# A change to a kernel

A Trainium2 kernel in raw Bass. Each change is traced through the code before it is run; then its result is given, and at the end why.

## The inputs

From the reference program:

~~~python
D_MODEL = 2048
BATCH = 1
SEQ = 256
DEPTH = 2
EXPAND = 2
W_MIX = EXPAND * D_MODEL
W_CONV = W_MIX // 2
CONV_GROUPS = 16
CONV_WIDTH = 3
N_RET_HEADS = 8
W_RET = W_MIX - W_CONV
RET_DV = W_RET // N_RET_HEADS
RET_DK = RET_DV // 2
W_QK = N_RET_HEADS * RET_DK
RET_CHUNK = 128
ROPE_THETA = 10000.0
NORM_EPS = 1e-6
W_IN_SPLITS = (W_CONV, W_CONV, W_CONV, W_CONV, W_QK, W_QK, W_RET, W_RET)
W_IN_TOTAL = sum(W_IN_SPLITS)
kernel_name = "hybrid_shortconv_retention_parallel_heads"
_drawn_inputs = setup_inputs
def setup_inputs(seed: int = 0) -> dict:
    key = jax.random.key(seed)
    ks = jax.random.split(key, 12)
    f32 = jnp.float32
    x = jax.random.normal(ks[0], (BATCH, SEQ, D_MODEL), f32)
    c = jax.random.normal(ks[1], (BATCH, D_MODEL), f32)
    offset = jax.random.randint(ks[2], (BATCH, 1), 0, 1024, dtype=jnp.int32)
    positions = jnp.arange(SEQ, dtype=jnp.int32)[None, :] + offset
    norm_pre = 1.0 + 0.05 * jax.random.normal(ks[3], (DEPTH, D_MODEL), f32)
    norm_post = 1.0 + 0.05 * jax.random.normal(ks[4], (DEPTH, D_MODEL), f32)
    w_ada = 0.1 * D_MODEL ** -0.5 * jax.random.normal(ks[5], (DEPTH, D_MODEL, 3 * D_MODEL), f32)
    b_ada = 0.01 * jax.random.normal(ks[6], (DEPTH, 3 * D_MODEL), f32)
    w_in = D_MODEL ** -0.5 * jax.random.normal(ks[7], (DEPTH, D_MODEL, W_IN_TOTAL), f32)
    conv_w = CONV_WIDTH ** -0.5 * jax.random.normal(ks[8], (DEPTH, CONV_WIDTH, W_CONV), f32)
    gn_gain = 1.0 + 0.05 * jax.random.normal(ks[9], (DEPTH, W_RET), f32)
    w_out = W_MIX ** -0.5 * jax.random.normal(ks[10], (DEPTH, W_MIX, D_MODEL), f32)
    return {"x": x, "c": c, "positions": positions, "norm_pre": norm_pre, "norm_post": norm_post,
            "w_ada": w_ada, "b_ada": b_ada, "w_in": w_in, "conv_w": conv_w,
            "gn_gain": gn_gain, "w_out": w_out}
def setup_inputs(seed=0):
    import zlib
    import numpy as np
    out = dict(_drawn_inputs(seed))
    spreads = {}
    factors = {'norm_pre': 6.423, 'norm_post': 8.0, 'b_ada': 3.971, 'gn_gain': 200.0}
    for name, (base, spread) in spreads.items():
        noise = np.random.default_rng([zlib.crc32(name.encode()), seed]).standard_normal(out[name].shape)
        drawn = base * np.exp(spread * noise) if base else spread * noise
        out[name] = __import__('jax').numpy.asarray(drawn.astype(out[name].dtype))
    for name, factor in factors.items():
        out[name] = (out[name] * factor).astype(out[name].dtype)
    return out
~~~

## The kernel

This version passes the check below. Parts that the changes do not touch are left out, as marked.

~~~python
import math
from collections import namedtuple
from contextlib import ExitStack
from itertools import chain
import numpy as np
import concourse.bass as bass
from concourse import mybir
F32 = mybir.dt.float32
F32R = mybir.dt.float32r
I32 = mybir.dt.int32
ALU = mybir.AluOpType
ACT = mybir.ActivationFunctionType
P = 128
D = 2048
S = 256
LAYERS = 2
KT = D // P
NT = S // P
# ... lines 19 to 23 left out
CONV_K = 3
# ... lines 25 to 29 left out
BLK = 512
TILES = BLK // P
CK = 4
GROUPS = KT // CK
TURNS = 4
NB = D // BLK
# ... lines 36 to 39 left out
QK, VV, GR, GC, UU, GG, GB = range(7)
BLOCKS = 7
BLOCK_COL = {VV: COL_V, GR: COL_GR, GC: COL_GC, UU: COL_U, GG: COL_G, GB: COL_GB}
OUT_ORDER = (0, 1, 2, 4, 5, 6, 7, 3)
PRM_B, PRM_PRE, PRM_GN, PRM_C, PRM_CW = 0, 96, 128, 160, 176
PRM = 272
FRONT_GROUPS = ((0, 2), (2, 2), (4, 4), (8, 4), (12, 4))
LAST_GROUP = len(FRONT_GROUPS) - 1
Chunk = namedtuple("Chunk", "out l j b g q first last k0 halves")
def chunk_table():
    table, q = [], 0
    for g, (k0, tiles) in enumerate(FRONT_GROUPS):
# ... lines 52 to 54 left out
    for l in range(LAYERS):
        for j in range(1 if l == 0 else 0, TURNS):
# ... lines 57 to 68 left out
FRONT = len(FRONT_GROUPS) * BLOCKS
# ... lines 70 to 79 left out
COLUMNS = [(0, g, None) for g in range(len(FRONT_GROUPS))] + [(1, g, i) for i in range(NT) for g in range(2)]
# ... lines 81 to 83 left out
FRONT_AFTER += [0] * BLOCKS
FRONT_CHUNKS = [(2 * g + part, kc) for g, (_, tiles) in enumerate(FRONT_GROUPS) for part in range(2)
                for kc in range(tiles)]
FRONT_FIRST = 2 * FRONT_GROUPS[0][1]
FRONT_BLOCKS = 2 * len(FRONT_GROUPS)
FRONT_SHARED = 6
FRONT_ROW = {1: 2, 4: 3, 8: 4, 11: 5, 15: 6, 18: 7, 22: 8, 25: 9}
# ... lines 91 to 103 stand in the diff
def steps(t):
    return FIRST if t == 0 else USUAL
ADA = [(part, g) for g in range(GROUPS) for part in (1, 0)]
ADA_CHUNKS = [[base(t) + s for s in at] for t, at in (
    (1, (11, 13, 15, 17)), (1, (20, 22, 23, 25)), (2, (0, 1, 2, 4)), (2, (7, 8, 10, 12)),
    (2, (15, 16, 18, 19)), (2, (22, 23, 25, 26)), (3, (2, 4, 7, 8)), (3, (12, 13, 15, 16)))]
ADA_SUM = [base(t) + s for t, s in ((1, 18), (1, 26), (2, 5), (2, 12), (2, 20), (2, 27), (3, 10), (3, 18))]
GATE_CHUNKS, GATE_SUM, GATE_AT = (0, 2, 4, 5), 6, 7
def front_after(n):
    at = FRONT_FIRST + sum(FRONT_AFTER[:n])
# ... lines 114 to 121 left out
def load_table():
    table = [("front", k, kc) for k, kc in FRONT_CHUNKS[:FRONT_FIRST]]
    for n, c in enumerate(CH):
        for m, at in enumerate(ADA_CHUNKS):
            if n in at:
                table.append(("ada", m, at.index(n)))
        if c.out and c.g in GATE_CHUNKS:
            table.append(("gate", NB * c.l + c.j, GATE_CHUNKS.index(c.g)))
# ... lines 130 to 138 left out
        at = [0] * SLOTS
# ... lines 140 to 144 left out
def build(nc, x, c, positions, norm_pre, norm_post, w_ada, b_ada, w_in, conv_w, gn_gain, w_out,
          consts, decay, out):
    ctx = ExitStack()
    with ctx:
        top = [-(-nc.sbuf_base // 64) * 64]
        def place(name, shape, dt=F32, at=None):
            offset = top[0] if at is None else at
            t = nc.alloc_sbuf_tensor_at(name, shape, dt, offset=offset)
            if at is None:
                size = 4
                for n in shape[1:]:
                    size *= n
                top[0] += -(-size // 32) * 32
            return t, offset
        def sb(name, shape, dt=F32):
            return place(name, shape, dt)[0]
        def sem(name):
            return ctx.enter_context(nc.semaphore(name))
        H, at_h = place("H", [P, KT, 2 * S], F32R)
        YC, at_yc = place("YC", [P, KT, 2 * S], F32R)
        YR, at_yr = place("YR", [P, KT, 2 * S], F32R)
        xt = sb("xt", [P, NT, D])
        stage = sb("stage", [P, SLOTS, CK, BLK])
        w_hi = sb("w_hi", [P, RING, 2, BLK], F32R)
        w_lo = sb("w_lo", [P, RING, 2, BLK], F32R)
        R1, R2, R3 = (sb(f"R{i}", [P, 4, S]) for i in (1, 2, 3))
        R4, at_r4 = place("R4", [P, 4, S])
        v_sb = sb("v_sb", [P, NT, BLK])
        dec = sb("dec", [P, 2, S])
        cos_t = sb("cos_t", [P, NT, HALF])
        sin_t = sb("sin_t", [P, NT, HALF])
        acc = sb("acc", [P, BLK])
        acc2 = sb("acc2", [P, BLK])
# ... lines 178 to 180 left out
        prm = sb("prm", [P, PRM])
        mod = sb("mod", [P, LAYERS, 2 * KT])
        ga = sb("ga", [P, LAYERS, KT])
        c_sum = sb("c_sum", [P, CK])
        c_silu = sb("c_silu", [P, KT])
# ... lines 186 to 193 left out
        mhalf = sb("mhalf", [P, 4])
        pos_i = sb("pos_i", [P, NT], I32)
        pos_f = sb("pos_f", [P, NT])
        assert top[0] <= nc.sbuf_usable_end, top
        rows, _ = place("rows", [P, 2, D], F32, at_h)
        og, _ = place("og", [P, NT, D], F32, at_h + 4 * 2 * D)
        part, _ = place("part", [P, BLOCKS, NT, BLK], F32, at_yc)
# ... lines 201 to 206 stand in the diff
        def tok(t):
            return wide(t).rearrange("p (i n) -> p i n", i=NT)
        def psum(name):
            return ctx.enter_context(nc.psum_tensor(name, [P, NT, BLK], F32))
        Z = [psum("Z0"), psum("Z1")]
        A, B = psum("A"), psum("B")
        def four(t):
            return t[:, :, :].rearrange("p a (q s) -> p (a q) s", q=2)
# ... lines 215 to 235 left out
        s_ga = sem("scale_gain_done")
# ... lines 237 to 256 left out
        s_p = sem("p_done")
        s_in = sem("inner_done")
        s_mv = sem("head_stats_done")
        s_rs = sem("head_rstd_done")
        s_yn = sem("heads_normalised")
        s_sgr = sem("silu_gr_done")
        s_mult = sem("heads_gated")
        s_tr = sem("heads_transposed")
# ... lines 265 to 272 stand in the diff
        s_trg = sem("conv_gate_transposed")
        s_ym = sem("yconv_done")
        s_yhi = sem("yconv_hi_done")
        s_ylo = sem("yconv_split")
        s_o0 = sem("out_first_tile")
        s_sq = sem("o_squared")
        s_og = sem("o_gated")
# ... lines 280 to 284 left out
        class Chain:
            def __init__(self, eng, s):
                self.eng, self.s, self.n = eng, s, 0
            def then(self, ins):
                ins.then_inc(self.s, 1)
                self.n += 1
            def wait(self):
                self.eng.wait_ge(self.s, self.n)
# ... lines 293 to 298 left out
        def taken(t, b):
            if t == 0:
                return {QK: (s_zc, 1), GR: (s_sgr, 1), UU: (s_cu, 1), GG: (s_sg, 1), GB: (s_gate, 1)}[b]
            return z_free(CH[base(t) + 4 * b].q)
        def fin(b):
            return (LAST_GROUP - 1) * BLOCKS + b + 1
        def front_tile(k, kc):
            i = PLACE["front", k, kc] % SLOTS
            cols = P * FRONT_GROUPS[k // 2][1]
            tile = front_stage[:, i, :, :].rearrange("p a n -> p (a n)").rearrange("p (a n) -> p a n", n=cols)
            return tile, s_fstage[i], STAGED["front", k, kc]
        def front_rows_of(k, kc):
            rows = CK * CK // FRONT_GROUPS[k // 2][1]
            return rows * kc, rows
        def front_acc(k):
            return acc if k % 2 == 0 else acc2
        def xt_bank(l, g):
            return A if l and g % 2 else B
# ... lines 317 to 320 left out
        def gc_buf(t):
            return part[:, GC, :, :] if t == 0 else tok(R3)
        def cu_buf(t):
            return part[:, UU, :, :] if t == 0 else tok(R2)
        def sg_buf(t):
            return part[:, GG, :, :] if t == 0 else tok(R3)
        def gate_buf(t):
            return part[:, GB, :, :] if t == 0 else tok(R2)
        def sgr_buf(t):
            return part[:, GR, :, :] if t == 0 else tok(R2)
        def yn_buf(t):
            return part[:, QK, :, :] if t == 0 else tok(R1)
# ... lines 333 to 340 stand in the diff
            if n == NEXT:
                return next_hi[:, h, :, :], next_lo[:, h, :, :]
            u = RING_NO[n, h] % RING
            return w_hi[:, u, :, :], w_lo[:, u, :, :]
        def w_free(n, h):
            if n == NEXT:
                return HALVES[AT_OUT[0, NB - 1, OUT_ORDER.index(GROUPS + 1)] + 1]
# ... lines 348 to 353 left out
        def tokens(i):
            return slice(0, S) if i is None else slice(i * P, (i + 1) * P)
# ... lines 356 to 360 left out
        def _(sp):
# ... lines 362 to 365 left out
            for what in LOADS:
# ... lines 367 to 369 left out
                if i >= SLOTS:
# ... lines 371 to 375 left out
                    else:
                        before = sum(a in ("ada", "gate") for a, _, _ in ring[:i - SLOTS])
                        sp.wait_ge(s_adac, before + 1)
                dst = stage[:, slot, :, :]
                if kind == "front":
                    k0, tiles = FRONT_GROUPS[n // 2]
# ... lines 382 to 385 left out
                elif kind == "ada":
                    part_, g = ADA[n]
                    col = part_ * D + g * BLK
                    sp.dma_start(dst, rows_of(w_ada[1, :, :], kc)[:, :, col:col + BLK]).then_inc(s_stage[slot], 16)
                elif kind == "gate":
                    col = 2 * D + (n % NB) * BLK
                    sp.dma_start(dst, rows_of(w_ada[n // NB, :, :], kc)[:, :, col:col + BLK])\
                        .then_inc(s_stage[slot], 16)
                else:
                    ch = CH[n]
                    if ch.out:
                        src = rows_of(w_out[ch.l, :, :], OUT_ORDER[ch.g])[:, :, ch.j * BLK:(ch.j + 1) * BLK]
                        sp.dma_start(dst, src).then_inc(s_stage[slot], 16)
                    else:
                        tiles = 2 * ch.halves
                        src = w_in[ch.l, ch.k0 * P:(ch.k0 + tiles) * P, :].rearrange("(a p) n -> p a n", p=P)
                        if ch.b == QK:
                            for part_ in range(2):
                                col = COL_Q + part_ * W_QK + ch.j * 2 * DK
                                sp.dma_start(dst[:, 0:tiles, part_ * 2 * DK:(part_ + 1) * 2 * DK],
                                             src[:, :, col:col + 2 * DK]).then_inc(s_stage[slot], 16)
                        else:
                            col = BLOCK_COL[ch.b] + ch.j * BLK
                            sp.dma_start(dst[:, 0:tiles, :], src[:, :, col:col + BLK]).then_inc(s_stage[slot], 16)
                    if n == 4:
                        sp.dma_start(dec[:, :, :], decay[0, :, :, :]).then_inc(s_dec, 16)
                    for t in turn_of(n):
                        if n - base(t) == steps(t).p + 6 and t < ALL_TURNS - 1:
                            sp.wait_ge(s_p, t + 1)
                            sp.dma_start(dec[:, :, :], decay[(t + 1) % TURNS, :, :, :]).then_inc(s_dec, 16)
# ... lines 416 to 422 left out
        def _(act):
            N = nc.scalar
            def cast(n, h):
# ... lines 426 to 429 left out
                N.copy(w_bufs(n, h)[0], stage[:, slot_of(n), 2 * h:2 * h + 2, :]).then_inc(s_hi, 1)
            def h_unit(l, g, half, i):
                group = g if l else max(m for m, (k0, _) in enumerate(FRONT_GROUPS) if k0 <= 4 * g + 2 * half)
                act.wait_ge(s_ga, len(FRONT_GROUPS) * l + group + 1)
# ... lines 434 to 437 left out
                for t in unit_tiles(half):
                    k = 4 * g + t
                    src = xt_bank(l, g)[:, :, t * P:(t + 1) * P]
                    dst = tmp_buf(g)[:, t, :].rearrange("p (i n) -> p i n", i=NT)
                    if i is not None:
                        src, dst = src[:, i, :], dst[:, i, :]
                    ins = N.activation(dst, src, ACT.Identity, bias=mod[:, l, k:k + 1], scale=ga[:, l, k:k + 1])
# ... lines 445 to 448 left out
            def square(l, nb, i):
# ... lines 450 to 456 left out
                N.activation(tok(R3)[:, i, :], zz[:, i, :], ACT.Square,
# ... lines 458 to 461 left out
            def x_squares(i):
                for piece in range(2):
                    act.wait_ge(s_xn, 2 * i + piece + 1)
                    junk = wide((R2, R4)[piece]) if i == 0 else part[:, piece, :, :].rearrange("p a s -> p (a s)")
                    N.activation(junk, xt[:, i, piece * D // 2:(piece + 1) * D // 2], ACT.Square,
# ... lines 467 to 469 left out
            for l in range(LAYERS):
# ... lines 471 to 476 left out
                act.dma_start(R1[48 * l:48 * l + 48, 2, 0:P],
                              conv_w[l, :, :].rearrange("k (r q) -> (k r) q", q=P)).then_inc(s_par, 16)
# ... lines 479 to 483 left out
            N.activation(c_cols[:, :, 0], prm[:, PRM_C:PRM_C + KT], ACT.Silu).then_inc(s_cs, 1)
            N.activation(c_silu[:, :], prm[:, PRM_C:PRM_C + KT], ACT.Silu).then_inc(s_cs, 1)
            act.wait_ge(s_x, 32)
            for i in range(NT):
                N.activation(part[:, 2 * i:2 * i + 2, :, :].rearrange("p a b c -> p (a b c)"), xt[:, i, :], ACT.Square,
                             accum_out=xsq[:, i, 0:1]).then_inc(s_xsq, 1)
            h_full(0, *FRONT_GROUPS[0])
            for n, ch in enumerate(CH):
                cast(n, 0)
                if n - SPILL < BLOCKS and n >= SPILL:
                    m = n - SPILL
                    act.wait_ge(s_pe, HALVES[m + 1])
                    N.copy(part[:, m, :, :], Z[m % 2][:, :, :]).then_inc(s_part, 1)
                if n == AT_IN[0, 0, 0, 2]:
                    act.wait_ge(s_ang, 1)
                    N.activation(sin_t[:, :, :], wide(R2)[:, 0:NT * HALF], ACT.Sin).then_inc(s_sin, 1)
                    N.activation(cos_t[:, :, :], wide(R2)[:, 0:NT * HALF], ACT.Sin, scale=0.5).then_inc(s_sin, 1)
# ... lines 501 to 505 left out
                if ch.out and ch.j == 0 and ch.g == 2:
                    act.wait_ge(s_pe, HALVES[AT_OUT[ch.l, 0, 0]])
                    gate_bias = b_ada[ch.l, 2 * D:3 * D]
                    act.dma_start(rows[:, 0, :], gate_bias.partition_broadcast(P)).then_inc(s_rows, 16)
                    act.dma_start(rows[:, 1, :], norm_post[ch.l, :].partition_broadcast(P)).then_inc(s_rows, 16)
# ... lines 511 to 518 left out
                if n < FRONT and ch.b == BLOCKS - 1 and ch.g < LAST_GROUP:
                    h_full(0, *FRONT_GROUPS[ch.g + 1])
# ... lines 521 to 524 left out
                for t in turn_of(n):
                    at, s = steps(t), n - base(t)
                    if s == at.qkt:
                        act.wait_ge(s_trq, t + 1)
                        if t == 0:
                            act.wait_ge(s_h, group_units(0, GROUPS - 1))
                        else:
                            act.wait_ge(*taken(t - 1, GB))
                        N.copy(R3[:, :, :], four(B)).then_inc(s_qkt, 1)
# ... lines 534 to 539 stand in the diff
                            act.wait_ge(s_fin, fin(GR))
                        else:
                            act.wait_ge(s_pe, z_done(t, GR))
                            act.wait_ge(s_rope, t + 1)
                        N.activation(sgr_buf(t), z_of(t, GR), ACT.Silu).then_inc(taken(t, GR)[0], 1)
                    if s == at.yn:
                        act.wait_ge(s_rs, t + 1)
                        act.wait_ge(s_trq, t + 1)
                        for q in range(4):
                            h, i = divmod(q, 2)
# ... lines 550 to 555 stand in the diff
                            k = 4 * (t % TURNS) + e
                            gain = prm[:, PRM_GN + KT * (t // TURNS) + k:PRM_GN + KT * (t // TURNS) + k + 1]
                            ins = N.activation(YR[:, k, 0:S], four(A)[:, e, :], ACT.Copy, scale=gain)
                        ins.then_inc(s_yrhi, 1)
                    if s == at.gcopy and t > 0:
# ... lines 561 to 575 stand in the diff
                        else:
                            act.wait_ge(s_pe, z_done(t, GG))
# ... lines 578 to 585 stand in the diff
            V = nc.vector
            me = Chain(dve, s_vd)
            def low(n, h):
                hi, lo = w_bufs(n, h)
                dve.wait_ge(s_hi, HALVES[n] + h + 1)
                V.tensor_tensor(lo, stage[:, slot_of(n), 2 * h:2 * h + 2, :], hi.bitcast(F32), ALU.subtract)\
                    .then_inc(s_lo, 1)
            def ada_chunk(what, kc, count):
# ... lines 594 to 602 left out
                for a in range(CK):
                    k = CK * kc + a
                    w = stage[:, i % SLOTS, a, :]
                    if k == 0:
                        ins = V.tensor_scalar(acc[:, :], w, c_silu[:, k:k + 1], None, ALU.mult)
                    else:
                        ins = V.scalar_tensor_tensor(acc[:, :], w, c_silu[:, k:k + 1], acc[:, :],
                                                     ALU.mult, ALU.add)
                    if a < CK - 1:
                        me.then(ins)
                        me.wait()
                    else:
                        ins.then_inc(s_adac, 1)
            def mods(k, l, part_, k0, tiles, bank):
                dve.wait_ge(s_sum, k + 1)
                cols = slice(part_ * KT + k0, part_ * KT + k0 + tiles)
                me.then(V.tensor_reduce(c_sum[:, 0:tiles], bank[:, 0:P * tiles].rearrange("p (t r) -> p t r", r=P),
                                        mybir.AxisListType.X, ALU.add))
                me.wait()
                V.tensor_tensor(mod[:, l, cols], c_sum[:, 0:tiles],
                                prm[:, PRM_B + 48 * l + cols.start:PRM_B + 48 * l + cols.stop], ALU.add)\
                    .then_inc(s_mod, 1)
            def gains(l, k0, tiles, count):
                dve.wait_ge(s_mod, count)
                V.scalar_tensor_tensor(ga[:, l, k0:k0 + tiles], mod[:, l, KT + k0:KT + k0 + tiles], 1.0,
                                       prm[:, PRM_PRE + KT * l + k0:PRM_PRE + KT * l + k0 + tiles],
                                       ALU.add, ALU.mult).then_inc(s_ga, 1)
            def h_split(l, g, half, i=None):
                k, lo = unit_tiles(half), tokens(i)
                tmp = tmp_buf(g)[:, k.start:k.stop, lo]
                k, hi = slice(4 * g + k.start, 4 * g + k.stop), slice(S + lo.start, S + lo.stop)
                unit = UNIT[l, g, half, i]
                dve.wait_ge(s_tmp, unit + 1)
                V.tensor_copy(H[:, k, lo], tmp).then_inc(s_hhi, 1)
                dve.wait_ge(s_hhi, unit + 1)
                V.tensor_tensor(H[:, k, hi], tmp, H[:, k, lo].bitcast(F32), ALU.subtract).then_inc(s_h, 1)
            def variance(src, col):
                var = var2[:, col:col + 1]
                me.then(V.tensor_reduce(var, src, mybir.AxisListType.X, ALU.add))
                me.wait()
                V.tensor_scalar(var, var, 1.0 / D, EPS, ALU.mult, ALU.add).then_inc(s_var, 1)
            def diagonal(i):
                V.tensor_scalar(diag[:, i, :], ident[:, 0:P], rs2[:, NT + i:NT + i + 1], None, ALU.mult)\
                    .then_inc(s_diag, 1)
            def gated(l, nb, i):
# ... lines 648 to 651 left out
                V.tensor_tensor(og[:, i, nb * BLK:(nb + 1) * BLK], zz[:, i, :], wide(R1)[:, 0:BLK], ALU.mult)\
                    .then_inc(s_og if i == 0 else z_free(CH[AT_OUT[l, nb, 0]].q)[0], 1)
            def gate_row(l, nb):
                dve.wait_ge(s_rows, 32 * (l + 1))
                dve.wait_ge(s_gsum, NB * l + nb + 1)
                cols = slice(nb * BLK, (nb + 1) * BLK)
                me.then(V.tensor_tensor(wide(R1)[:, 0:BLK], B[:, 0, :], rows[:, 0, cols], ALU.add))
                me.wait()
                V.tensor_tensor(wide(R1)[:, 0:BLK], wide(R1)[:, 0:BLK], rows[:, 1, cols], ALU.mult)\
# ... lines 661 to 664 left out
            def x_new(l, i, piece):
                if piece == 0:
                    dve.wait_ge(s_pow, 2 + 2 * i if l == 0 else 6 + i)
                    if i == 0:
                        dve.wait_ge(s_og, NB * (l + 1))
                    else:
                        dve.wait_ge(*z_free(CH[AT_OUT[l, NB - 1, 0]].q))
                cols = slice(piece * D // 2, (piece + 1) * D // 2)
                V.scalar_tensor_tensor(xt[:, i, cols], og[:, i, cols], rs2[:, i:i + 1], xt[:, i, cols],
                                       ALU.mult, ALU.add).then_inc(s_xn, 1)
# ... lines 675 to 680 stand in the diff
                sums = front_acc(k)[:, 0:P * FRONT_GROUPS[k // 2][1]]
                dve.wait_ge(sem_, value)
                if kc == 1:
                    dve.wait_ge(s_sum, k - 1)
                for a in range(rows_):
                    c_a = c_silu[:, at + a:at + a + 1]
                    if (kc, a) == (1, 0):
                        ins = V.tensor_scalar(sums, tile[:, a, :], c_a, None, ALU.mult)
                    else:
                        me.wait()
                        ins = V.scalar_tensor_tensor(sums, tile[:, a, :], c_a, sums, ALU.mult, ALU.add)
                    me.then(ins)
                me.wait()
                dve.sem_inc(s_fv, 1)
            def front_row(k):
                cols = slice(0, P * FRONT_GROUPS[k // 2][1])
                dve.wait_ge(s_front, front_done(k, front_last(k)))
                if k < FRONT_SHARED:
                    if k > 1:
                        dve.wait_ge(s_sum, k - 1)
                    V.tensor_copy(front_acc(k)[:, cols], A[:, k % 2, cols]).then_inc(s_row, 1)
                else:
                    V.tensor_tensor(front_acc(k)[:, cols], A[:, k % 2, cols], front_acc(k)[:, cols], ALU.add)\
                        .then_inc(s_row, 1)
            def front_mods(k):
                mods(k, 0, 1 - k % 2, *FRONT_GROUPS[k // 2], A[:, k % 2, :])
                if k % 2:
                    gains(0, *FRONT_GROUPS[k // 2], k + 1)
            V.memset(ones[:, :], 1.0).then_inc(s_ones, 1)
            V.memset(c_cols[:, :, :], 0.0).then_inc(s_ones, 1)
            for i, (col, n) in enumerate(((PRM_PRE, 80), (PRM_B, 96), (PRM_CW, 96))):
                dve.wait_ge(s_tp, i + 1)
                V.tensor_copy(prm[:, col:col + n], (Z[0], Z[0], Z[1])[i][:, i % 2, 0:n]).then_inc(s_prm, 1)
            dve.wait_ge(s_prm, 3)
            dve.wait_ge(s_xsq, 2)
            V.tensor_scalar(var2[:, NT:2 * NT], xsq[:, :, 0], 1.0 / D, EPS, ALU.mult, ALU.add).then_inc(s_var, 1)
# ... lines 717 to 725 left out
            for n, ch in enumerate(CH):
                low(n, 0)
                for m in range(BLOCKS, FRONT):
# ... lines 729 to 736 left out
                    dst = v_sb[:, :, :] if (was.g, was.b) == (LAST_GROUP, VV) else part[:, was.b, :, :]
                    V.tensor_tensor(dst, Z[m % 2][:, :, :], part[:, was.b, :, :], ALU.add).then_inc(s_fin, 1)
# ... lines 739 to 766 left out
                if n < FRONT and ch.g < LAST_GROUP:
                    if ch.b == BLOCKS - 1:
                        k0, tiles = FRONT_GROUPS[ch.g + 1]
# ... lines 770 to 774 left out
                for m, at_n in enumerate(ADA_SUM):
# ... lines 776 to 779 left out
                    if n == at_n + 2:
                        part_, g = ADA[m]
                        mods(FRONT_BLOCKS + m, 1, part_, CK * g, CK, A[:, 0, :])
                        if m % 2:
                            gains(1, CK * g, CK, FRONT_BLOCKS + m + 1)
                if ch.out and ch.g in GATE_CHUNKS:
                    kc = GATE_CHUNKS.index(ch.g)
                    ada_chunk(("gate", NB * ch.l + ch.j, kc), kc, ada_seen)
# ... lines 788 to 793 left out
                for t in turn_of(n):
                    at, s = steps(t), n - base(t)
                    if s == at.rope:
                        every = [tab[:, :, :].rearrange("p i (o f) -> p i o f", o=1).broadcast_to([P, NT, 8, HALF])
                                 for tab in (cos_t, sin_t)]
                        z = z_of(t, QK).rearrange("p i (o f) -> p i o f", f=HALF)
                        r1, r2 = (tok(r).rearrange("p i (o f) -> p i o f", f=HALF) for r in (R1, R2))
# ... lines 801 to 804 left out
                        else:
                            dve.wait_ge(s_pe, z_done(t, QK))
                            dve.wait_ge(s_trg if t > 1 else s_trq, t)
                        V.tensor_tensor(r1, z, every[0], ALU.mult)
                        V.tensor_tensor(r2, z, every[1], ALU.mult).then_inc(taken(t, QK)[0], 1)
                    if s == at.radd:
                        r1, r2 = (wide(r).rearrange("p (o e f) -> p o e f", e=2, f=HALF) for r in (R1, R2))
                        dve.wait_ge(*taken(t, QK))
                        V.tensor_tensor(r1[:, :, 0, :], r1[:, :, 0, :], r2[:, :, 1, :], ALU.subtract)
                        V.tensor_tensor(r1[:, :, 1, :], r1[:, :, 1, :], r2[:, :, 0, :], ALU.add).then_inc(s_rope, 1)
                    if s == at.p:
                        dve.wait_ge(s_sc, t + 1)
                        dve.wait_ge(s_dec, 16 * (t + 1))
                        if t == 1:
                            dve.wait_ge(s_in, 1)
                        for h in range(2):
                            V.tensor_tensor(p_buf(t)[:, h, 0:S], A[:, h, 0:S], dec[:, h, :], ALU.mult)
                            ins = V.tensor_tensor(p_buf(t)[:, h, S:S + P], A[:, h, S:S + P], dec[:, h, 0:P], ALU.mult)
                        ins.then_inc(s_p, 1)
                    if s == at.stats:
                        dve.wait_ge(s_in, t + 1)
                        for q in range(4):
                            me.then(V.bn_stats(stats[:, q, :], B[:, q // 2, (q % 2) * DV:(q % 2 + 1) * DV]))
                        me.wait()
                        if t:
                            dve.wait_ge(s_rs, t)
                        for q in range(4):
                            ins = V.bn_aggr(mv[:, q, :], stats[:, q, :])
                        ins.then_inc(s_mv, 1)
                    if s == at.mult:
                        dve.wait_ge(s_yn, t + 1)
                        dve.wait_ge(*taken(t, GR))
                        V.tensor_tensor(yn_buf(t), yn_buf(t), sgr_buf(t), ALU.mult).then_inc(s_mult, 1)
                    if s == at.yrlo:
                        dve.wait_ge(s_yrhi, t + 1)
                        for e in range(TILES):
                            k = 4 * (t % TURNS) + e
                            gain = prm[:, PRM_GN + KT * (t // TURNS) + k:PRM_GN + KT * (t // TURNS) + k + 1]
                            ins = V.scalar_tensor_tensor(YR[:, k, S:2 * S], four(A)[:, e, :], gain,
                                                         YR[:, k, 0:S].bitcast(F32), ALU.mult, ALU.subtract)
                        ins.then_inc(s_yrlo, 1)
                    if s == at.cu:
                        if t == 0:
                            dve.wait_ge(s_fin, fin(UU))
                        else:
# ... lines 850 to 883 stand in the diff
                for piece in range(2):
                    x_new(1, i, piece)
        @block.gpsimd
        def _(pool):
            G = nc.gpsimd
            me = Chain(pool, s_pd)
            def step(ins):
                me.then(ins)
                me.wait()
            def rstd(k, cols):
                pool.wait_ge(s_var, k)
                G.tensor_tensor(rs2[:, cols], var2[:, cols], mhalf[:, cols], ALU.pow).then_inc(s_pow, 1)
            step(G.memset(mhalf[:, :], -0.5))
# ... lines 897 to 900 left out
            step(G.tensor_copy(pos_f[:, :], pos_i[:, :]))
            for i in range(NT):
                step(G.tensor_scalar(ang[:, i * HALF:(i + 1) * HALF], ident[:, P:P + HALF], pos_f[:, i:i + 1], None,
                                     ALU.mult))
# ... lines 905 to 909 left out
            for scale in (2.0 ** 20, 2.0 ** 10, 1.0):
                step(G.tensor_scalar(m, ang, 1.0 / (turn * scale), None, ALU.mult))
                step(G.tensor_scalar(m, m, whole, None, ALU.add))
                step(G.tensor_scalar(m, m, whole, None, ALU.subtract))
                for piece in (c1, c2, c3):
                    step(G.tensor_scalar(u, m, piece * scale, None, ALU.mult))
                    step(G.tensor_tensor(ang, ang, u, ALU.subtract))
            edge = float(np.nextafter(np.float32(math.pi), np.float32(0)))
            step(G.tensor_scalar(ang, ang, edge, None, ALU.min))
            step(G.tensor_scalar(ang, ang, -edge, None, ALU.max))
            pool.sem_inc(s_ang, 1)
            pool.wait_ge(s_sin, 2)
            half_angle = cos_t[:, :, :]
# ... lines 923 to 930 stand in the diff
                me.wait()
                me.then(G.tensor_tensor(rs4[:, :], rs4[:, :], mhalf[:, :], ALU.pow))
                me.then(G.tensor_scalar(nb4[:, :], mv[:, :, 0], -1.0, None, ALU.mult))
                me.wait()
                G.tensor_tensor(nb4[:, :], nb4[:, :], rs4[:, :], ALU.mult).then_inc(s_rs, 1)
                if t == TURNS - 1:
                    for i in range(NT):
# ... lines 938 to 942 left out
        def _(pe):
# ... lines 944 to 955 left out
            def products(n, h, i):
                ch = CH[n]
                z = Z[ch.q % 2]
                for a in (2 * h, 2 * h + 1):
                    k = ch.k0 + a
                    if ch.out:
                        y, k = (YC, k) if k < KT else (YR, k - KT)
                    else:
                        y = H
                    hh, hl = y[:, k, i * P:(i + 1) * P], y[:, k, S + i * P:S + (i + 1) * P]
# ... lines 966 to 992 left out
            def front_chunk(k, kc):
# ... lines 994 to 998 left out
                for a in range(rows_):
                    col = COL * (a % CK)
                    ins = T.matmul(A[col:col + COL, k % 2, 0:P * FRONT_GROUPS[k // 2][1]], c_cols[:, at + a, :],
# ... lines 1002 to 1004 left out
            def over_partitions(bank, src=acc, tiles=TILES):
# ... lines 1006 to 1008 left out
            def front_sum(k):
                pe.wait_ge(s_row, k + 1)
                over_partitions(A[:, k % 2, :], front_acc(k), FRONT_GROUPS[k // 2][1])
            def x_columns(l, g, tile=None):
                k0, tiles = (CK * g, CK) if l else FRONT_GROUPS[g]
# ... lines 1014 to 1019 left out
            def turned(dst, src):
                for e in range(4):
                    for i in range(NT):
                        ins = T.transpose(dst[:, e, i * P:(i + 1) * P], src[:, i, e * P:(e + 1) * P], I)
                return ins
# ... lines 1025 to 1036 left out
            for n, ch in enumerate(CH):
# ... lines 1038 to 1044 left out
                if n not in chain(*BY_TILES):
                    z_wait(n)
                    for h in range(ch.halves):
# ... lines 1048 to 1050 left out
                        if ch.out and ch.j == 0 and h == 0:
                            g = OUT_ORDER[ch.g]
                            pe.wait_ge(s_ylo if g < GROUPS else s_yrlo, TURNS * ch.l + g % GROUPS + 1)
# ... lines 1054 to 1059 left out
                if n < FRONT and ch.g < LAST_GROUP:
                    if ch.b == 1:
                        pe.wait_ge(s_tmp, FRONT_GROUPS[ch.g + 1][0] // 2)
                        x_columns(0, ch.g + 1)
                if n in FRONT_SUM:
                    front_sum(FRONT_SUM[n])
                if n == NEXT + 1:
                    pe.wait_ge(s_tmp, group_units(1, 1))
                    x_columns(1, 3)
                for m, at_n in enumerate(ADA_SUM):
                    if n == at_n:
                        pe.wait_ge(s_adac, GROUPS * (m + 1))
# ... lines 1072 to 1078 stand in the diff
                            pe.wait_ge(s_yrlo, t + 1)
                        over_partitions(A[:, 0, :])
                if ch.out and ch.g == GATE_SUM:
                    m = NB * ch.l + ch.j
                    pe.wait_ge(s_adac, GROUPS * (len(ADA) + m + 1))
                    pe.wait_ge(s_cv, TURNS * (ch.l + 1))
                    if m:
                        pe.wait_ge(s_gp, m)
                    T.matmul(B[:, 0, :], ones[:, :], acc[:, :], start=True, stop=True).then_inc(s_gsum, 1)
                for t in turn_of(n):
                    at, s = steps(t), n - base(t)
                    if s == at.trq:
                        pe.wait_ge(s_rope, t + 1)
# ... lines 1092 to 1106 stand in the diff
                            T.matmul(A[:, h, 0:S], k[:, 0:P], q, start=True, stop=True)
                            ins = T.matmul(A[:, h, S:S + P], k[:, P:S], q[:, P:S], start=True, stop=True)
                        ins.then_inc(s_sc, 1)
                    if s == at.inner:
                        pe.wait_ge(s_p, t + 1)
                        if t == 0:
                            pe.wait_ge(s_fin, fin(VV))
                        else:
                            pe.wait_ge(*taken(t, VV))
                        for h in range(2):
                            v0, v1 = (v_sb[:, i, h * DV:(h + 1) * DV] for i in range(NT))
                            p = p_buf(t)
                            T.matmul(B[:, h, 0:DV], p[:, h, 0:P], v0, start=True, stop=True)
                            T.matmul(B[:, h, DV:2 * DV], p[:, h, P:2 * P], v0, start=True, stop=False)
                            ins = T.matmul(B[:, h, DV:2 * DV], p[:, h, 2 * P:3 * P], v1, start=False, stop=True)
                        ins.then_inc(s_in, 1)
                    if s == at.tr:
                        pe.wait_ge(s_mult, t + 1)
                        pe.wait_ge(s_p, t + 1 if t else 2)
                        pe.wait_ge(s_mod, FRONT_BLOCKS + sum(m_at + 2 <= n for m_at in ADA_SUM))
# ... lines 1127 to 1146 stand in the diff
    cst[:, :P] = np.eye(P, dtype=np.float32)
    cst[:, P:] = f[None, :]
    gamma = 1.0 - 2.0 ** (-5.0 - np.arange(HEADS))
    diff = np.arange(S)[None, :] - np.arange(P)[:, None]
    dec = np.where(diff[None] >= 0, gamma[:, None, None] ** np.maximum(diff, 0)[None], 0.0) * DK ** -0.5
    dec = dec.reshape(TURNS, 2, P, S).transpose(0, 2, 1, 3)
    return cst, np.ascontiguousarray(dec.astype(np.float32))
_INS = ["x", "c", "positions", "norm_pre", "norm_post", "w_ada", "b_ada", "w_in", "conv_w", "gn_gain", "w_out"]
def kernel(**inputs):
# ... lines 1156 to 1166 left out
    args.append(nc.dram_tensor("out", (1, S, D), F32, kind="ExternalOutput").ap())
# ... lines 1168 to 1170 left out
~~~

## The check

Each version is built for the chip and then run in the instruction-level simulator with its race detector on. The run must end, and the outputs must be finite and agree with the reference within bounds. A version can fail by a data race, a semaphore race, a deadlock, NaN or inf, wrong values, a read of memory that it has not written, or a refusal by the build. The simulator fills memory that was never written with NaN and refuses most reads of bytes that still belong to an earlier tile. The race detector takes semaphore waits and drains, with what follows from them, as order. Queue order serves between TensorE's matmuls and transposes, except in the row-tile case below; on another engine it does not order a compute instruction's write after an earlier compute instruction's read, whatever the distance. It also counts as data races, when nothing orders them, two engines on one PSUM bank and 32-partition quadrant, reads included; two matmuls from different row tiles of one tiling mode into one bank and quadrant; and two Pool instructions in which different Q7 cores both read or both write the same 16 partitions, the cores being counted from each operand's start partition. A wait on an engine's compute instruction covers its earlier compute instructions. Most reads of SBUF or PSUM bytes last written under another tensor's name are refused, padding included.

## Change 1, to the kernel above

~~~diff
--- before.py
+++ after.py
@@ -91,13 +91,13 @@
 FRONT_SUM = {1: 2, 4: 3, 8: 4, 11: 5, 16: 6, 18: 7, 23: 8, 25: 9}
 FRONT_MOD = {3: 2, 6: 3, 10: 4, 13: 5, 18: 6, 20: 7, 25: 8, 27: 9}
 Steps_at = namedtuple("Steps_at", "rope radd trq qkt v scores p inner stats sgr yn mult tr yrhi yrlo"
-                      " gcopy cu trc y0 conv sg gate trg ymul yhi ylo")
+                      " gcopy cu back tap sg gate ymul trg yhi ylo")
 USUAL = Steps_at(rope=5, radd=6, trq=6, qkt=8, v=9, scores=7, p=9, inner=9, stats=11, sgr=13, yn=13, mult=14,
-                 tr=14, yrhi=16, yrlo=17, gcopy=17, cu=21, trc=21, y0=23, conv=24, sg=25, gate=29, trg=29,
-                 ymul=31, yhi=32, ylo=33)
+                 tr=14, yrhi=16, yrlo=17, gcopy=17, cu=21, back=22, tap=(22, 24, 25), sg=25, gate=29,
+                 ymul=30, trg=30, yhi=32, ylo=33)
 FIRST = Steps_at(rope=2, radd=3, trq=4, qkt=6, v=3, scores=6, p=8, inner=9, stats=11, sgr=7, yn=13, mult=13,
-                 tr=17, yrhi=19, yrlo=20, gcopy=99, cu=8, trc=9, y0=11, conv=12, sg=9, gate=10, trg=21,
-                 ymul=23, yhi=24, ylo=25)
+                 tr=17, yrhi=19, yrlo=20, gcopy=99, cu=8, back=9, tap=(9, 11, 12), sg=9, gate=10,
+                 ymul=15, trg=21, yhi=23, ylo=24)
 ALL_TURNS = LAYERS * TURNS
 def base(t):
     return AT_IN[0, 0, 0, LAST_GROUP] if t == 0 else AT_IN[t // TURNS, t % TURNS, 0, 0]
@@ -201,6 +201,10 @@
         next_hi, _ = place("next_hi", [P, 2, 2, BLK], F32R, at_yr)
         next_lo, _ = place("next_lo", [P, 2, 2, BLK], F32R, at_yr + 4 * 4 * BLK)
         front_stage, _ = place("front_stage", [P, SLOTS, CK, BLK], F32, at_yr)
+        taps = [place(f"taps{j}", [P, CONV_K, BLK], F32, at_yr + 4 * 2 * S * 4 * (j + 1) + (0 if j else 4 * 2 * S * 4))[0]
+                for j in range(TURNS - 1)]
+        behind = [place(f"behind{j}", [P, 2, NT, BLK], F32, at_yc + 4 * 2 * S * 4 * j)[0] for j in range(TURNS)]
+        behind_0, _ = place("behind_0", [P, 2, NT, BLK], F32, at_yr + 4 * 2 * S * 4)
         c_cols, _ = place("c_cols", [P, KT, COL], F32, at_r4)
         def wide(t):
             return t[:, :, :].rearrange("p a s -> p (a s)")
@@ -265,8 +269,9 @@
         s_yrhi = sem("yret_hi_done")
         s_yrlo = sem("yret_split")
         s_cu = sem("cu_done")
-        s_trc = sem("cu_transposed")
-        s_y0 = sem("conv_last_tap")
+        s_taps = sem("conv_taps_loaded")
+        s_zero = sem("first_tokens_zeroed")
+        s_back = sem("cu_moved_back")
         s_cv = sem("conv_done")
         s_sg = sem("silu_g_done")
         s_gate = sem("conv_gate_done")
@@ -333,8 +338,11 @@
         def p_buf(t):
             at = part[:, VV, :, :].rearrange("p a s -> p (a s)") if t < 2 else wide(R4)
             return at[:, 0:2 * 3 * P].rearrange("p (h s) -> p h s", h=2)
-        def cu_bank(t):
-            return four(A if t == 0 else B)
+        def behind_buf(t):
+            return behind[t % TURNS] if t else behind_0
+        def tap_row(t, k):
+            row = taps[t % TURNS][:, k, :] if t % TURNS < TURNS - 1 else v_sb[:, k, :] if k < 2 else acc2[:, :]
+            return row.rearrange("p (o f) -> p o f", o=1).broadcast_to([P, NT, BLK])
         def gate_bank(t):
             return four(B if t == 0 else A)
         def w_bufs(n, h):
@@ -534,6 +542,8 @@
                     if s == at.v and t > 0:
                         act.wait_ge(s_pe, z_done(t, VV))
                         act.wait_ge(s_in, t)
+                        if t == TURNS:
+                            act.wait_ge(s_cv, t)
                         N.copy(v_sb[:, :, :], z_of(t, VV)).then_inc(taken(t, VV)[0], 1)
                     if s == at.sgr:
                         if t == 0:
@@ -550,6 +560,16 @@
                             ins = N.activation(yn_buf(t)[:, i, h * DV:(h + 1) * DV], B[:, h, i * DV:(i + 1) * DV],
                                                ACT.Identity, bias=nb4[:, q:q + 1], scale=rs4[:, q:q + 1])
                         ins.then_inc(s_yn, 1)
+                    if s == (at.yn if t else 2):
+                        if t == 0:
+                            act.wait_ge(s_ga, len(FRONT_GROUPS))
+                        else:
+                            act.wait_ge(s_cv, t)
+                        j = t % TURNS
+                        for k in range(CONV_K):
+                            row = conv_w[t // TURNS, k, j * BLK:(j + 1) * BLK]
+                            dst = taps[j][:, k, :] if j < TURNS - 1 else v_sb[:, k, :] if k < 2 else acc2[:, :]
+                            act.dma_start(dst, row.partition_broadcast(P)).then_inc(s_taps, 16)
                     if s == at.yrhi:
                         act.wait_ge(s_tr, t + 1)
                         for e in range(TILES):
@@ -561,15 +581,14 @@
                         act.wait_ge(s_pe, z_done(t, GC))
                         act.wait_ge(s_sc, t + 1)
                         N.copy(gc_buf(t), z_of(t, GC)).then_inc(taken(t, GC)[0], 1)
-                    if s == at.y0:
-                        act.wait_ge(s_trc, t + 1)
-                        act.wait_ge(s_in, t + 1)
-                        if t:
-                            act.wait_ge(s_ylo, t)
-                        for e in range(TILES):
-                            w = PRM_CW + 48 * (t // TURNS) + KT * (CONV_K - 1) + 4 * (t % TURNS) + e
-                            ins = N.activation(R4[:, e, :], cu_bank(t)[:, e, :], ACT.Copy, scale=prm[:, w:w + 1])
-                        ins.then_inc(s_y0, 1)
+                    if s == at.back:
+                        act.wait_ge(*taken(t, UU))
+                        act.wait_ge(s_zero, t + 1)
+                        cu, b = cu_buf(t), behind_buf(t)
+                        for n_back in (1, 2):
+                            to = b[:, n_back - 1, :, :]
+                            act.dma_start(to[n_back:P, :, :], cu[0:P - n_back, :, :]).then_inc(s_back, 16)
+                            act.dma_start(to[0:n_back, 1, :], cu[P - n_back:P, 0, :]).then_inc(s_back, 16)
                     if s == at.sg:
                         if t == 0:
                             act.wait_ge(s_fin, fin(GG))
@@ -578,8 +597,8 @@
                             act.wait_ge(*taken(t, UU))
                         N.activation(sg_buf(t), z_of(t, GG), ACT.Silu).then_inc(taken(t, GG)[0], 1)
                     if s == at.yhi:
-                        act.wait_ge(s_ym, t + 1)
-                        N.copy(YC[:, 4 * (t % TURNS):4 * (t % TURNS) + 4, 0:S], R4[:, :, :]).then_inc(s_yhi, 1)
+                        act.wait_ge(s_trg, t + 1)
+                        N.copy(YC[:, 4 * (t % TURNS):4 * (t % TURNS) + 4, 0:S], gate_bank(t)).then_inc(s_yhi, 1)
             squares(1, NB - 1)
         @block.vector
         def _(dve):
@@ -675,6 +694,25 @@
             def x_end(i):
                 dve.wait_ge(s_xsq, 2 + 2 * i + 2)
                 variance(xsq[:, i, :], NT + i)
+            def conv_tap(t, n_back):
+                row, b = tap_row(t, CONV_K - 1 - n_back), behind_buf(t)
+                if n_back == 0:
+                    dve.wait_ge(s_taps, 16 * CONV_K * (t + 1))
+                    dve.wait_ge(s_in, t + 1)
+                    if t:
+                        dve.wait_ge(s_trg, t)
+                    dve.wait_ge(*taken(t, UU))
+                    me.then(V.tensor_tensor(tok(R4), cu_buf(t), row, ALU.mult))
+                    return
+                at_ = b[:, n_back - 1, :, :]
+                dve.wait_ge(s_back, 64 * t + 32 * n_back)
+                me.then(V.tensor_tensor(at_, at_, row, ALU.mult))
+                me.wait()
+                ins = V.tensor_tensor(tok(R4), tok(R4), at_, ALU.add)
+                if n_back == CONV_K - 1:
+                    ins.then_inc(s_cv, 1)
+                else:
+                    me.then(ins)
             def front_rows(k, kc):
                 tile, sem_, value = front_tile(k, kc)
                 at, rows_ = front_rows_of(k, kc)
@@ -850,34 +888,25 @@
                             dve.wait_ge(s_pe, z_done(t, UU))
                             dve.wait_ge(*taken(t, GC))
                         V.tensor_tensor(cu_buf(t), z_of(t, UU), gc_buf(t), ALU.mult).then_inc(taken(t, UU)[0], 1)
-                    if s == at.conv:
-                        dve.wait_ge(s_y0, t + 1)
-                        for back in (1, 2):
-                            for e in range(TILES):
-                                w = PRM_CW + 48 * (t // TURNS) + KT * (CONV_K - 1 - back) + 4 * (t % TURNS) + e
-                                ins = V.scalar_tensor_tensor(R4[:, e, back:S], cu_bank(t)[:, e, 0:S - back],
-                                                             prm[:, w:w + 1], R4[:, e, back:S], ALU.mult, ALU.add)
-                                if back == 1:
-                                    me.then(ins)
-                            if back == 1:
-                                me.wait()
-                        ins.then_inc(s_cv, 1)
+                    for n_back in range(CONV_K):
+                        if s == at.tap[n_back]:
+                            conv_tap(t, n_back)
                     if s == at.gate:
                         if t == 0:
                             dve.wait_ge(s_fin, fin(GB))
                         else:
                             dve.wait_ge(s_pe, z_done(t, GB))
-                            dve.wait_ge(s_trc, t + 1)
+                            dve.wait_ge(s_cv, t + 1)
                         dve.wait_ge(*taken(t, GG))
                         V.tensor_tensor(gate_buf(t), z_of(t, GB), sg_buf(t), ALU.mult).then_inc(taken(t, GB)[0], 1)
                     if s == at.ymul:
-                        dve.wait_ge(s_trg, t + 1)
+                        dve.wait_ge(*taken(t, GB))
                         dve.wait_ge(s_cv, t + 1)
-                        V.tensor_tensor(R4[:, :, :], gate_bank(t), R4[:, :, :], ALU.mult).then_inc(s_ym, 1)
+                        V.tensor_tensor(tok(R4), gate_buf(t), tok(R4), ALU.mult).then_inc(s_ym, 1)
                     if s == at.ylo:
                         dve.wait_ge(s_yhi, t + 1)
                         k = slice(4 * (t % TURNS), 4 * (t % TURNS) + 4)
-                        V.tensor_tensor(YC[:, k, S:2 * S], R4[:, :, :], YC[:, k, 0:S].bitcast(F32), ALU.subtract)\
+                        V.tensor_tensor(YC[:, k, S:2 * S], gate_bank(t), YC[:, k, 0:S].bitcast(F32), ALU.subtract)\
                             .then_inc(s_ylo, 1)
             for i in range(NT):
                 o_end(1, i)
@@ -923,8 +952,19 @@
             step(G.tensor_tensor(half_angle, half_angle, half_angle, ALU.mult))
             step(G.tensor_scalar(half_angle, half_angle, -2.0, 1.0, ALU.mult, ALU.add))
             pool.sem_inc(s_tab, 1)
+            def zeros(t):
+                for n_back in (1, 2):
+                    ins = G.memset(behind_buf(t)[0:n_back, n_back - 1, 0, :], 0.0)
+                    if n_back == 1:
+                        me.then(ins)
+                me.wait()
+                ins.then_inc(s_zero, 1)
+            pool.wait_ge(s_ga, len(FRONT_GROUPS))
+            zeros(0)
             for t in range(ALL_TURNS):
                 pool.wait_ge(s_mv, t + 1)
+                if t:
+                    zeros(t)
                 if t:
                     pool.wait_ge(s_yn, t)
                 me.then(G.tensor_scalar(rs4[:, :], mv[:, :, 1], EPS, None, ALU.add))
@@ -1072,7 +1112,7 @@
                         pe.wait_ge(s_mod, FRONT_BLOCKS + m)
                         t, s = max((t, n - base(t)) for t in turn_of(n))
                         if s < USUAL.scores:
-                            pe.wait_ge(s_ym, t)
+                            pe.wait_ge(s_ylo, t)
                         elif s < USUAL.tr:
                             pe.wait_ge(s_p, t + 1)
                         else:
@@ -1092,15 +1132,16 @@
                         if t == 0:
                             pe.wait_ge(s_tmp, group_units(0, GROUPS - 1))
                         else:
-                            pe.wait_ge(s_cv, t)
                             pe.wait_ge(s_yn, t)
+                        if t > 1:
+                            pe.wait_ge(s_ylo, t - 1)
                         if t == TURNS:
                             pe.wait_ge(s_tmp, group_units(1, GROUPS - 1))
                         turned(four(B), tok(R1)).then_inc(s_trq, 1)
                     if s == at.scores:
                         pe.wait_ge(s_qkt, t + 1)
                         if t:
-                            pe.wait_ge(s_ym if t > 1 else s_cv, t)
+                            pe.wait_ge(s_ylo if t > 1 else s_p, t)
                         pe.wait_ge(s_mod, FRONT_BLOCKS + sum(m_at + 2 <= n for m_at in ADA_SUM))
                         for h in range(2):
                             q, k = R3[:, h, :], R3[:, 2 + h, :]
@@ -1127,20 +1168,11 @@
                         if t == 1:
                             pe.wait_ge(s_yrlo, 1)
                         turned(four(A), yn_buf(t)).then_inc(s_tr, 1)
-                    if s == at.trc:
-                        pe.wait_ge(*taken(t, UU))
-                        if t:
-                            pe.wait_ge(s_yn, t + 1)
-                        else:
-                            pe.wait_ge(s_p, 1)
-                        if t == 1:
-                            pe.wait_ge(s_ym, 1)
-                        turned(cu_bank(t), cu_buf(t)).then_inc(s_trc, 1)
                     if s == at.trg:
-                        pe.wait_ge(*taken(t, GB))
+                        pe.wait_ge(s_ym, t + 1)
                         pe.wait_ge(s_yrlo if t else s_yn, t + 1 if t else 2)
                         pe.wait_ge(s_mod, FRONT_BLOCKS + sum(m_at + 2 <= n for m_at in ADA_SUM))
-                        turned(gate_bank(t), gate_buf(t)).then_inc(s_trg, 1)
+                        turned(gate_bank(t), tok(R4)).then_inc(s_trg, 1)
 def constants():
     f = (np.float32(10000.0) ** (-np.arange(HALF, dtype=np.float32) / np.float32(HALF))).astype(np.float32)
     cst = np.zeros((P, P + HALF), np.float32)
~~~

### Trace

1. Hunks in order.
 - Step tables: `trc`, `y0`, `conv` give way to `back`, `tap`; `ymul` now precedes `trg`.
 - New aliases: `taps0..2` and `behind_0` in YR, `behind0..3` in YC.
 - Semaphores: `s_taps`, `s_zero`, `s_back` replace `s_trc`, `s_y0`.
 - `cu_bank` goes; `behind_buf` and `tap_row` arrive.
 - ACT: an extra wait at `v` for t=4, tap-row DMAs, the shift DMAs at `back`, and `yhi` reading PSUM.
 - DVE: `conv_tap`, and `gate`, `ymul`, `ylo` edited.
 - Pool: `zeros(t)`.
 - PE: `s_ym`/`s_cv` waits become `s_ylo`/`s_yn`/`s_p`; `trc` is removed; `trg` transposes R4.

2. Addresses. One k row of YR or YC is 2048 B, so four make 8192 B. `taps0` and `taps1` both start at `at_yr`+16384, `taps2` at +24576, 6144 B each. `behind_0` is YR+8192..16384. `behind1..3` are YC+8192, +16384, +24576. `part` blocks are 4096 B: QK 0, VV 4096, GR 8192, GC 12288, UU 16384, GG 20480, GB 24576. No allocation grows.

3. Does turn 0 overwrite live `front_stage` bytes? The tap loads and `zeros(0)` wait for `s_ga` at 5. The last `gains` follows `s_sum`, which follows PE's `front_chunk` reads, and DVE's `front_rows` reads are earlier on that same engine. The order holds through that wait.

4. Is `behind` completely written? `to[n_back:P, :, :]` fills rows from n_back for both token tiles; `to[0:n_back, 1, :]` takes the last n_back rows of tile 0; `behind_buf(t)[0:n_back, n_back - 1, 0, :]` is zeroed. These three cover everything without overlap, so there is no unwritten read. Both memsets start at partition 0, so the same Q7 core is involved, and their bytes differ.

5. Does `zeros(t)` hit live `part` data? `zeros(1)` touches GR and GC after `s_mv` 2, and DVE has by then done `mult(0)` (turn 0 step 13) and `cu(0)` (step 8). `zeros(2)` touches UU, which turn 0's shift DMAs read; DVE passed `s_back` 64 at tap 2 of turn 0 before `s_mv` 3. `zeros(3)` touches GB, read by `ymul(0)` at 15. `zeros(4)` follows `s_mv` 5, whose `s_in` 5 follows layer 0's output matmuls on PE. Clear.

6. Tap rows. Turn 1 reuses `taps0`'s bytes after `act.wait_ge(s_cv, t)`. Turn 3 uses `v_sb` and `acc2`; ACT already has `s_rs` 4, so `inner(3)` has read `v_sb`, and turn 4's `v` waits for `s_cv` 4. DVE waits for the full 48(t+1), and the next three loads are issued only after `s_cv` t+1. Hence no later load can fill that count.

7. R4. `tap[0]` waits for `s_in` t+1 (the p buffer or `c_cols` read) and `s_trg` t (the previous transpose). The next add comes after `me.wait()`. `ymul` waits for `s_cv`, `trg` for `s_ym`. R2: `gate` overwrites the shift source only after `s_cv` t+1, and the next `rope` waits for `s_trg` t, which implies that `ymul` has read R2.

8. PSUM after the removed waits. `trc` carried waits for `s_yn`, `s_p` and `s_ym`, guarding banks it alone wrote. `yhi` and `ylo` now read the gate bank, ordered by `s_yhi`. In A, `scores(t)` for t>1 waits for `s_ylo` t; at t=1 `s_p` 1 is enough because turn 0's gate bank is B. In B, `trq(2)` waits for `s_ylo` 1, and `trg(0)` waits for `s_yn` 2. The gate matmul keeps `s_cv`: DVE took `s_yn` at `mult` before it, so ACT's read of B is included. The ADA sum at (2,5) waits for `s_ylo` 2, produced at turn 1 step 33, the same n; PE reaches it after that n's products, so no cycle shows.

9. Deadlock at turn 0, step 9: DVE tap 0 waits for `s_in` 1. PE's `inner` needs `s_p` 1 from DVE step 8 and `s_fin` for VV, issued earlier. ACT's `back` needs `s_cu` from DVE step 8 and `s_zero` 1 from Pool. No circle appears in the printed lines; the omitted middle of DVE's loop is not judged.

10. The shift completions. ACT issues four DMAs per turn with no wait between them, each `.then_inc(s_back, 16)`: two for n_back=1, then two for n_back=2. DVE waits with `dve.wait_ge(s_back, 64 * t + 32 * n_back)`. At t=0 tap 1 asks for 32 and tap 2 for 64; at t=3, 224 and 256; at t=7, 480 and 512. Can 32 be met by the wrong DMAs?

11. Each DMA raises its count in pieces. The Trainium skill's page "DMA: Bandwidth & Descriptors" says DMAs from one issuing engine do not complete in FIFO order, and that in-flight DMAs sharing a semaphore let later completions fill an earlier threshold. The first DMA covers 127 partitions, so by that page's rule one engine carries its data and the other 15 counts are posted at once. The small row copies also post early, so 32 can be reached with the first copy still moving. No line puts a wait between the n_back=1 and n_back=2 pairs.

12. Consequence at tap 1: `V.tensor_tensor(at_, at_, row, ALU.mult)` reads and overwrites `b[:, 0]`, possibly before its copy lands. The steps between `back` (9) and tap 1 (11) make this unlikely in time but do not order it. Tap 2's wait for 64(t+1) is a whole total and sound, since the next turn's DMAs follow DVE's later `cu`.

13. Operands: broadcasts on the free axis, SBUF inputs starting at partition 0, fp32 PSUM reads by ACT and DVE. These are legal.

14. Weighing: all other new accesses closed. The wait at 64t+32 can be met by increments of different DMAs on every turn, first at turn 0. The same defect permits a data race on `behind_0`, but the ambiguous wait is its origin. A semaphore race is forecast.

Verdict before the run: it fails with a semaphore race (chance of passing: 10 in 100).

### Result

The version failed with a semaphore race.

~~~text
SemaphoreRace: DVE (I-3318) waits for semaphore $162 cu_moved_back >= 32, which can be met by Activation (I-1179) (incremented it to 16), Activation (I-1180) (incremented it to 32) and also by Activation (I-1181) (incremented it to 48), Activation (I-1182) (incremented it to 64): on hardware the wait may pass after either.
~~~

## Trying a fix

Steps 10 and 11 found it. I-1179 and I-1180 are the n_back=1 pair at turn 0, I-1181 and I-1182 the n_back=2 pair; DVE's I-3318 is tap 1, asking `s_back` for 32. Only 64(t+1) names a complete set, so both taps must ask for it.

~~~diff
--- before.py
+++ after.py
@@ -706,5 +706,5 @@
                     return
                 at_ = b[:, n_back - 1, :, :]
-                dve.wait_ge(s_back, 64 * t + 32 * n_back)
+                dve.wait_ge(s_back, 64 * (t + 1))
                 me.then(V.tensor_tensor(at_, at_, row, ALU.mult))
                 me.wait()
~~~

At 64(t+1) all four shift DMAs of the turn must have completed. The next four follow DVE's `cu` of the next turn, after both tap waits, so they cannot fill the count. All four are issued together at `back` without waiting for a tap, so no cycle arises, and no semaphore or memory is added. The main risk is a fault that the first stop hid, in the PSUM banks or the reused YC and YR bytes; the printed waits seem to cover them. Chance of passing: 83 in 100.

The patched version passed the check.

The run confirms that waiting for `64 * (t + 1)` at both taps removes the race; a chip was not tried. It cures the fault with more order than needed: tap 1 now waits for the `n_back` 2 copies too, giving up that overlap. "both taps must ask for it" is false: tap 1 needs only its own pair, which a semaphore of its own could count in full. No other printed place needs mending.

## Why change 1 failed

The deciding rule stands in the message and in the Trainium skill's page "DMA: Bandwidth & Descriptors": copies from one issuing engine are not completed in FIFO order, and copies in flight on one semaphore can fill each other's thresholds.

Before the change no DMA moved this data: PE transposed `cu`, and `s_trc` rose once a turn, when the transposes were done.

A chip would be exposed too: tap 1 could multiply `b[:, 0]` before its copy lands and have the product overwritten. Wrong output on a chip is not run.

The trace in hindsight. The forecast was right, for the true cause; steps 10 and 11 decided it. One point in step 11 is false: "The small row copies also post early". By the page's rule the one-row copy of 512 elements, if carried as one 512-element dimension, runs on 16 engines and posts 0 early; only the two-row copy does, 14. With 15 from the 127-partition copy and 2 from the 126-partition copy (14 engines), 31 of the 32 need no data. Step 8 is false where it says that `trc` alone wrote the banks that its waits guarded: `scores` and `tr` write A too, and `trq` and `inner` write B. The data race on `behind_0` that step 14 names is a consequence, and the patched version lacks it. Step 12's claim that tap 2's full-total wait is sound is borne out: the patched version keeps that total and passes. The pass also settles step 9's open part of the DVE loop for this checker.

To carry over. When several DMAs in flight increment one semaphore, check that each wait asks for the whole outstanding total; a wait for only the earlier ones needs either a semaphore of its own, or the later increments ordered after the wait or after the increments that it counts.
